# Rebalanced background modulation work and engine order across the FFN and attention handovers

A Trainium2 kernel in Tile, reviewed for correctness before it was run.

## The reference

~~~python
import jax, jax.numpy as jnp
from jax import lax
import numpy as np
D_MODEL = 2048
BATCH = 1
SEQ = 256
DEPTH = 2
N_A = DEPTH // 2
N_B = DEPTH - N_A
POOL_WINDOWS = (2, 4, 8, 16)
N_POOL_GROUPS = len(POOL_WINDOWS)
POOL_GROUP_DIM = D_MODEL // N_POOL_GROUPS
QK_NOPE_DIM = 128
QK_ROPE_DIM = 64
V_HEAD_DIM = 128
N_HEADS = D_MODEL // V_HEAD_DIM
KV_LORA_RANK = D_MODEL // 4
Q_LORA_RANK = ((1536 * D_MODEL // 7168 + 127) // 128) * 128
Q_HEAD_DIM = QK_NOPE_DIM + QK_ROPE_DIM
SM_SCALE = Q_HEAD_DIM ** -0.5
ROPE_THETA = 10000.0
Q_BLOCK = 128
FFN_DIM = ((8 * D_MODEL // 3 + 255) // 256) * 256
N_MOD = 6
EPS = 1e-6
kernel_name = "yoco_pool_mla_adaln_trunk"
def rmsnorm(x, g):
    x32 = x.astype(jnp.float32)
    y = x32 * lax.rsqrt(jnp.mean(x32 * x32, axis=-1, keepdims=True) + EPS)
    return (y * g.astype(jnp.float32)).astype(x.dtype)
def modulate(h, shift, scale):
    return h * (1.0 + scale[:, None, :]) + shift[:, None, :]
def rope_tables(positions):
    inv_freq = 1.0 / (ROPE_THETA ** (jnp.arange(0, QK_ROPE_DIM, 2, dtype=jnp.float32) / QK_ROPE_DIM))
    ang = positions.astype(jnp.float32)[..., None] * inv_freq
    return jnp.cos(ang), jnp.sin(ang)
def apply_rope(t, cos, sin):
    half = t.shape[-1] // 2
    t1, t2 = t[..., :half], t[..., half:]
    return jnp.concatenate([t1 * cos - t2 * sin, t2 * cos + t1 * sin], axis=-1).astype(t.dtype)
def pool_mixer(h, w_grp, scale):
    B, S, D = h.shape
    hf = h.astype(jnp.float32)
    csum = jnp.cumsum(hf, axis=1)
    t = jnp.arange(S)
    outs = []
    for g, w in enumerate(POOL_WINDOWS):
        lo, hi = g * POOL_GROUP_DIM, (g + 1) * POOL_GROUP_DIM
        cs = csum[..., lo:hi]
        lag = jnp.pad(cs, ((0, 0), (w, 0), (0, 0)))[:, :S]
        cnt = jnp.minimum(t + 1, w).astype(jnp.float32)[None, :, None]
        outs.append((cs - lag) / cnt - hf[..., lo:hi])
    d = jnp.stack(outs, axis=2).astype(h.dtype)
    y = jnp.einsum('bsgc,gcd->bsgd', d, w_grp).reshape(B, S, D)
    return y * scale
def swiglu(h, w_gate, w_up, w_down):
    return (jax.nn.silu(h @ w_gate) * (h @ w_up)) @ w_down
def shared_kv(h, w_dkv, kv_norm, w_uk, w_uv, w_kr, cos, sin):
    B, S, _ = h.shape
    ckv = rmsnorm(h @ w_dkv, kv_norm)
    k_nope = (ckv @ w_uk).reshape(B, S, N_HEADS, QK_NOPE_DIM)
    v = (ckv @ w_uv).reshape(B, S, N_HEADS, V_HEAD_DIM)
    k_rope = apply_rope(h @ w_kr, cos, sin)
    return k_nope, k_rope, v
def causal_mla_attention(q_nope, q_rope, k_nope, k_rope, v):
    B, S, H, _ = q_nope.shape
    nblk = S // Q_BLOCK
    key_idx = jnp.arange(S)
    def to_blocks(t):
        return jnp.moveaxis(t.reshape((B, nblk, Q_BLOCK) + t.shape[2:]), 1, 0)
    def one_block(args):
        qn, qr, blk = args
        s = (jnp.einsum('bqhd,bkhd->bhqk', qn, k_nope, preferred_element_type=jnp.float32)
             + jnp.einsum('bqhr,bkr->bhqk', qr, k_rope, preferred_element_type=jnp.float32))
        q_idx = blk * Q_BLOCK + jnp.arange(Q_BLOCK)
        mask = key_idx[None, :] <= q_idx[:, None]
        p = jax.nn.softmax(jnp.where(mask, s * SM_SCALE, -jnp.inf), axis=-1)
        return jnp.einsum('bhqk,bkhd->bqhd', p.astype(v.dtype), v)
    o = lax.map(one_block, (to_blocks(q_nope), to_blocks(q_rope), jnp.arange(nblk)))
    return jnp.moveaxis(o, 0, 1).reshape(B, S, H * V_HEAD_DIM)
def mla_mixer(h, kv, w_dq, q_norm, w_uq, w_o, cos, sin):
    B, S, _ = h.shape
    cq = rmsnorm(h @ w_dq, q_norm)
    q = (cq @ w_uq).reshape(B, S, N_HEADS, Q_HEAD_DIM)
    q_nope = q[..., :QK_NOPE_DIM]
    q_rope = apply_rope(q[..., QK_NOPE_DIM:], cos[:, :, None, :], sin[:, :, None, :])
    k_nope, k_rope, v = kv
    o = causal_mla_attention(q_nope, q_rope, k_nope, k_rope, v)
    return o @ w_o
def setup_inputs(seed: int = 0) -> dict:
    key = jax.random.key(seed)
    ks = jax.random.split(key, 32)
    f32 = jnp.float32
    def nrm(k, shape, std):
        return jax.random.normal(k, shape, f32) * std
    def gain(k, shape):
        return 1.0 + 0.02 * jax.random.normal(k, shape, f32)
    D, F, H = D_MODEL, FFN_DIM, N_HEADS
    positions = (jax.random.randint(ks[2], (BATCH, 1), 0, 1024, dtype=jnp.int32)
                 + jnp.arange(SEQ, dtype=jnp.int32)[None, :])
    return {
        "x": nrm(ks[0], (BATCH, SEQ, D), 1.0),
        "c": nrm(ks[1], (BATCH, D), 1.0),
        "positions": positions,
        "mod_w": nrm(ks[3], (DEPTH, D, N_MOD * D), 0.5 * D ** -0.5),
        "mod_b": nrm(ks[4], (DEPTH, N_MOD * D), 0.02),
        "norm_mix": gain(ks[5], (DEPTH, D)),
        "norm_ffn": gain(ks[6], (DEPTH, D)),
        "pool_w": nrm(ks[7], (N_A, N_POOL_GROUPS, POOL_GROUP_DIM, POOL_GROUP_DIM), POOL_GROUP_DIM ** -0.5),
        "pool_scale": gain(ks[8], (N_A, D)),
        "kv_mod_w": nrm(ks[9], (D, 2 * D), 0.5 * D ** -0.5),
        "kv_mod_b": nrm(ks[10], (2 * D,), 0.02),
        "kv_in_norm": gain(ks[11], (D,)),
        "w_dkv": nrm(ks[12], (D, KV_LORA_RANK), D ** -0.5),
        "kv_norm": gain(ks[13], (KV_LORA_RANK,)),
        "w_uk": nrm(ks[14], (KV_LORA_RANK, H * QK_NOPE_DIM), KV_LORA_RANK ** -0.5),
        "w_uv": nrm(ks[15], (KV_LORA_RANK, H * V_HEAD_DIM), KV_LORA_RANK ** -0.5),
        "w_kr": nrm(ks[16], (D, QK_ROPE_DIM), D ** -0.5),
        "w_dq": nrm(ks[17], (N_B, D, Q_LORA_RANK), D ** -0.5),
        "q_norm": gain(ks[18], (N_B, Q_LORA_RANK)),
        "w_uq": nrm(ks[19], (N_B, Q_LORA_RANK, H * Q_HEAD_DIM), Q_LORA_RANK ** -0.5),
        "w_o": nrm(ks[20], (N_B, H * V_HEAD_DIM, D), (H * V_HEAD_DIM) ** -0.5),
        "ffn_gate": nrm(ks[21], (DEPTH, D, F), D ** -0.5),
        "ffn_up": nrm(ks[22], (DEPTH, D, F), D ** -0.5),
        "ffn_down": nrm(ks[23], (DEPTH, F, D), F ** -0.5),
        "final_norm": gain(ks[24], (D,)),
    }
def reference(x, c, positions, mod_w, mod_b, norm_mix, norm_ffn, pool_w, pool_scale,
              kv_mod_w, kv_mod_b, kv_in_norm, w_dkv, kv_norm, w_uk, w_uv, w_kr,
              w_dq, q_norm, w_uq, w_o, ffn_gate, ffn_up, ffn_down, final_norm):
    cos, sin = rope_tables(positions)
    sc = jax.nn.silu(c)
    kv = None
    for i in range(DEPTH):
        shift_m, scale_m, gate_m, shift_f, scale_f, gate_f = jnp.split(sc @ mod_w[i] + mod_b[i], N_MOD, axis=-1)
        if i == N_A:
            kv_shift, kv_scale = jnp.split(sc @ kv_mod_w + kv_mod_b, 2, axis=-1)
            h_kv = modulate(rmsnorm(x, kv_in_norm), kv_shift, kv_scale)
            kv = shared_kv(h_kv, w_dkv, kv_norm, w_uk, w_uv, w_kr, cos, sin)
        h = modulate(rmsnorm(x, norm_mix[i]), shift_m, scale_m)
        if i < N_A:
            y = pool_mixer(h, pool_w[i], pool_scale[i])
        else:
            j = i - N_A
            y = mla_mixer(h, kv, w_dq[j], q_norm[j], w_uq[j], w_o[j], cos, sin)
        x = x + gate_m[:, None, :] * y
        h = modulate(rmsnorm(x, norm_ffn[i]), shift_f, scale_f)
        x = x + gate_f[:, None, :] * swiglu(h, ffn_gate[i], ffn_up[i], ffn_down[i])
    return rmsnorm(x, final_norm)
_drawn_inputs = setup_inputs
def setup_inputs(seed=0):
    import zlib
    import numpy as np
    out = dict(_drawn_inputs(seed))
    spreads = {}
    factors = {'norm_mix': 8.0,
     'norm_ffn': 6.677,
     'pool_scale': 8.0,
     'kv_mod_b': 8.0,
     'kv_in_norm': 26.648,
     'kv_norm': 33.003,
     'q_norm': 26.88,
     'final_norm': 8.107}
    for name, (base, spread) in spreads.items():
        noise = np.random.default_rng([zlib.crc32(name.encode()), seed]).standard_normal(out[name].shape)
        drawn = base * np.exp(spread * noise) if base else spread * noise
        out[name] = __import__('jax').numpy.asarray(drawn.astype(out[name].dtype))
    for name, factor in factors.items():
        out[name] = (out[name] * factor).astype(out[name].dtype)
    return out
~~~

## The kernel before

This version passed the check below.

Parts that the change does not touch are left out, as marked.

~~~python
from contextlib import ExitStack, nullcontext
import numpy as np
import concourse.bass as bass
import concourse.tile as tile
from concourse import mybir
from concourse._compat import with_exitstack
F32 = mybir.dt.float32
F32R = mybir.dt.float32r
I32 = mybir.dt.int32
BF16 = mybir.dt.bfloat16
AF = mybir.ActivationFunctionType
ALU = mybir.AluOpType
AX = mybir.AxisListType
P = 128
T = 256
NT = T // P
D = 2048
KD = D // P
CH = 512
ND = D // CH
F = 5632
NF = F // CH
DEPTH = 2
H = 16
NOPE = 128
ROPE = 64
HALF = ROPE // 2
QH = NOPE + ROPE
LORA = 512
KL = LORA // P
KO = H * NOPE // CH
SCALE = QH ** -0.5
EPS = 1e-6
WINDOWS = (2, 4, 8, 16)
NEG = -1e30
MAGIC = 12582912.0
STRIP = 32
NSTRIP = P // STRIP
C_ID = 0
C_MASK = C_ID + P
C_FREQ = C_MASK + P
C_SIGN = C_FREQ + 1
C_SEL = C_SIGN + 1
C_PAIR = C_SEL + NSTRIP
C_SHORT = C_PAIR + 2
SHORT = max(WINDOWS)
C_END = C_SHORT + len(WINDOWS) * SHORT
BAND_W = T + P
FFN_STEPS = "p0 p1 t0 p2 t1 p3 t2 p4 p5 d0 t3 t4 p6 t5 d1 p7 t6 p8 t7 p9 t8 d2 p10 t9 t10 d3".split()
GROUPS = ([0, 1, 2], [3, 4, 5], [6, 7, 8], [9, 10])
BEGUN = 6
ASIDE = 5
FFN0_UNITS, MLA_UNITS, HEAD_UNITS, WO_UNITS, FFN1_UNITS = 95, 4, 16, 8, 60
KNOWN = (1, 3, 5, 7, 9, 10, 11, 12)
LATE, MLA_LATE, WO_LATE = 3, 5, 3
V_C, V_NM, V_NF, V_KVIN, V_KVN, V_QN, V_PS, V_B, V_KB, V_END = 0, 16, 48, 80, 96, 100, 104, 120, 312, 344
def shape_constants():
    con = np.zeros((P, C_END), np.float32)
    con[:, C_ID:C_ID + P] = np.eye(P, dtype=np.float32)
    q = np.arange(P)
    con[:, C_MASK:C_MASK + P] = np.where(q[None, :] <= q[:, None], 0.0, NEG)
    freq = (10000.0 ** (-np.arange(0, ROPE, 2, dtype=np.float64) / ROPE)).astype(np.float32)
    con[:, C_FREQ] = freq[q % HALF]
    con[:, C_SIGN] = np.where(q % ROPE < HALF, -1.0, 1.0)
    for i in range(NSTRIP):
        con[i * STRIP, C_SEL + i] = 1.0
        con[i * STRIP, C_PAIR + i % 2] = 1.0
    for g, w in enumerate(WINDOWS):
        cnt = np.arange(1, w + 1).astype(np.float32)
        con[:, C_SHORT + g * SHORT:C_SHORT + g * SHORT + w] = w * (np.float32(1.0) / cnt)
    return con
@with_exitstack
def tile_trunk(ctx: ExitStack, tc: tile.TileContext, a: dict, out: bass.AP):
    nc = tc.nc
    sync, act, dve, pe, pool = nc.sync, nc.scalar, nc.vector, nc.tensor, nc.gpsimd
    const = ctx.enter_context(tc.tile_pool(name="const", bufs=1))
    work = ctx.enter_context(tc.tile_pool(name="work", bufs=1))
    psum = ctx.enter_context(tc.tile_pool(name="psum", bufs=8, space=bass.MemoryType.PSUM))
    dram = ctx.enter_context(tc.tile_pool(name="dram", bufs=1, space=bass.MemoryType.DRAM))
# ... lines 80 to 83 left out
    def raw_t(shape, dt=F32):
        return work.tile(shape, dt, tag="raw", bufs=6, name=nm("raw"))
    def hl_t(shape, dt=F32R):
        return work.tile(shape, dt, tag="hl", bufs=6, name=nm("hl"))
    def act_t(shape, dt=F32R):
        return work.tile(shape, dt, tag="act", bufs=8, name=nm("act"))
    def t2k(shape, dt=F32):
        return work.tile(shape, dt, tag="t2k", bufs=7, name=nm("t2k"))
    def small(shape, dt=F32, bufs=4):
        return work.tile(shape, dt, tag="sm", bufs=bufs, name=nm("sm"))
    def gate_t(shape, dt=F32):
        return work.tile(shape, dt, tag="gate", bufs=1, name=nm("gate"))
    def ps_t():
        return psum.tile([P, CH], F32, tag="ps", name=nm("ps"))
    x = const.tile([P, NT, D], F32, name="x")
    xn = [act_t([P, D], F32) for _ in range(NT)]
    con = const.tile([P, C_END], F32, name="con")
    ident = con[:, C_ID:C_ID + P]
    mask = con[:, C_MASK:C_MASK + P]
    vcol = const.tile([P, V_END], F32, name="vcol")
# ... lines 104 to 107 left out
    def load_ahead():
        kt = len(ahead)
        ahead.append(raw_t([P, 1, NSTRIP, CH]))
        sync.dma_start(ahead[kt].rearrange("p k i n -> p (k i n)"), a["mod_w"][0, kt * P:(kt + 1) * P, :D])
# ... lines 112 to 119 left out
    load_ahead()
    band = hl_t([P, len(WINDOWS), BAND_W], F32)
    lag_int, lag = t2k([P, T], I32), t2k([P, T])
    pool.iota(lag_int, pattern=[[1, T]], base=0, channel_multiplier=-1)
    load_ahead()
    ones = const.tile([P, P], F32, name="ones")
    pool.memset(ones, 1.0)
    mhalf = const.tile([P, NT], F32, name="mhalf")
    pool.memset(mhalf, -0.5)
    s_strip = const.tile([P, KD, STRIP], F32, name="s_strip")
    one_strip = const.tile([P, STRIP], F32, name="one_strip")
    bcol = const.tile([P, 5, KD], F32, name="bcol")
    gm_col = const.tile([P, KD], F32, name="gm_col")
    ps_col = vcol[:, V_PS:V_PS + KD]
    s_col = const.tile([P, KD], F32, name="s_col")
    s_row = const.tile([P, D], F32, name="s_row")
    pool.memset(s_strip, 0.0)
    pool.memset(one_strip, 0.0)
    pool.memset(one_strip[:, 0:1], 1.0)
    act.activation(s_col, vcol[:, V_C:V_C + KD], AF.Silu)
    dve.tensor_copy(s_strip[:, :, 0], s_col)
# ... lines 141 to 153 left out
    cols = const.tile([P, 10, KD], F32, name="cols")
    class Part:
        def __init__(self, w, tiles, done):
            self.w, self.tiles, self.done, self.n = w, tiles, done, 0
        def unit(self):
            if self.n == 0:
                self.sums = work.tile([P, KD], F32, tag="sums", bufs=3, name=nm("sums"))
# ... lines 161 to 167 left out
    class Strips:
# ... lines 169 to 178 left out
        def use(self, r):
# ... lines 180 to 192 left out
            if self.kt == KD:
                self.done(self.columns())
        def sum(self, weights, r, last):
            first = self.bank is None
            if first:
# ... lines 198 to 221 left out
    def gate_to(name, first):
        col = cols[:, C_SM0, :]
        row = dram.tile([KD, P], F32, name=nm("row"))
# ... lines 225 to 236 left out
    L_TILES = 6 * KD
# ... lines 238 to 251 left out
    held = [False]
    def hold():
        held[0] = True
    def release(left, units):
        held[0] = False
        goal[0], credit[0] = left, 0.0
        rate[0] = (len(background) - left) / units
    def tick():
        credit[0] += rate[0]
        while credit[0] >= 1.0 and not held[0]:
            credit[0] -= 1.0
            if len(background) > goal[0]:
                pump(1)
    def plan(left, units):
        pump(len(background) - goal[0])
        goal[0], credit[0] = left, 0.0
        rate[0] = (len(background) - left) / units if units else 0.0
    def flush(*ins):
        if not ins:
            while pending:
                pending.pop(0)[1]()
            return
        todo = [f for wait, f in pending if wait == 0]
        pending[:] = [(wait - 1, f) for wait, f in pending if wait]
        with ExitStack() as queue:
            for i in ins:
                queue.enter_context(tc.issue_after(i.ins))
            for f in todo:
                f()
    def split(r, shape):
# ... lines 282 to 297 left out
    def w_early(src):
        early[repr(src)] = w_unit(src)
    def proj_unit(banks, t_, hi, lo, first, last, toks=range(NT)):
        for part in [[tok] for tok in toks] if last else [toks]:
            order = [(w, i, k, tok) for w, i in ((hi, 0), (hi, 1), (lo, 0)) for k in range(KL) for tok in part]
            for n, (w, i, k, tok) in enumerate(order):
                pe.matmul(banks[tok], lhsT=t_[:, i, k, tok * P:(tok + 1) * P], rhs=w[:, k, :],
                          start=first and n < len(part), stop=last and n >= len(order) - len(part))
    def products(bank, t_, hi, lo, tok, first, last, swapped=False):
        parts = ((hi, 0), (lo, 0), (hi, 1)) if swapped else ((hi, 0), (hi, 1), (lo, 0))
        order = [(w, i, k) for w, i in parts for k in range(KL)]
        def product(n, w, i, k):
            pe.matmul(bank, lhsT=t_[:, i, k, tok * P:(tok + 1) * P], rhs=w[:, k, :], start=first and n == 0,
                      stop=last and n == len(order) - 1)
        return [lambda n=n, o=o: product(n, *o) for n, o in enumerate(order)]
    def proj(src, tiles):
        banks = [ps_t() for _ in range(NT)]
        for u in range(len(tiles)):
            hi, lo = w_unit(src[u])
            proj_unit(banks, tiles[u], hi, lo, u == 0, u == len(tiles) - 1)
        return banks
    ssq = [None]
    def stat_start():
        ssq[0] = work.tile([P, NT, ND], F32, tag="ssq", bufs=2, name=nm("ssq"))
    def stat_piece(tok, j, src=None):
        junk = work.tile([P, CH], BF16, tag="junk", bufs=1, name=nm("junk"))
        src = x[:, tok, :] if src is None else src
        act.activation(junk, src[:, j * CH:(j + 1) * CH], AF.Square, accum_out=ssq[0][:, tok, j:j + 1])
    def rsqrt_mean(dst, ss, n):
        v = small([P, NT])
        dve.tensor_scalar(out=v, in0=ss, scalar1=1.0 / n, scalar2=EPS, op0=ALU.mult, op1=ALU.add)
        pool.tensor_tensor(out=dst, in0=v, in1=mhalf, op=ALU.pow)
    def stat_finish():
        with tc.high_priority(offset=2000):
            ss = small([P, NT])
            dve.tensor_reduce(out=ss, in_=ssq[0], axis=AX.X, op=ALU.add)
            rstd = work.tile([P, NT], F32, tag="rstd", bufs=2, name=nm("rstd"))
            rsqrt_mean(rstd, ss, D)
        return rstd
    def run(*lists):
        for fs in lists:
            for f in fs:
                f()
    ordered = {mybir.EngineType.PE, mybir.EngineType.Activation, mybir.EngineType.DVE}
    class Handover:
        def __init__(self, old, banks, piece, blocks, c_scale, c_shift):
# ... lines 344 to 346 left out
            self.rstd = work.tile([P, NT], F32, tag="rstd", bufs=2, name=nm("rstd"))
            self.turned = {}
        def old(self, tok):
            return [f for n, (t_, hi, lo, first) in enumerate(self.old_units)
                    for f in products(self.banks[tok], t_, hi, lo, tok, first, n == len(self.old_units) - 1)]
        def start(self):
            dve.tensor_reduce(out=self.rest, in_=ssq[0][:, :, :ND - 1], axis=AX.X, op=ALU.add)
            dve.tensor_scalar(out=self.rest, in0=self.rest, scalar1=1.0 / D, scalar2=EPS, op0=ALU.mult, op1=ALU.add)
        def norm(self, tok):
            v = small([P, 1])
            dve.scalar_tensor_tensor(out=v, in0=ssq[0][:, tok, ND - 1:], scalar=1.0 / D, in1=self.rest[:, tok:tok + 1],
                                     op0=ALU.mult, op1=ALU.add)
            pool.tensor_tensor(out=self.rstd[:, tok:tok + 1], in0=v, in1=mhalf[:, 0:1], op=ALU.pow)
        def scale(self, tok, j):
            self.turned[tok, j] = t2k([P, CH]), ps_t().rearrange("p (k t) -> p k t", k=KL), t2k([P, KL, P])
            (dve if j == 0 else pool).tensor_scalar(out=self.turned[tok, j][0], in0=x[:, tok, j * CH:(j + 1) * CH],
                                                    scalar1=self.rstd[:, tok:tok + 1], scalar2=None, op0=ALU.mult)
        def turn(self, tok, j):
            xr, pt, _ = self.turned[tok, j]
            for k in range(KL):
                pe.transpose(pt[:, k, :], xr[:, k * P:(k + 1) * P], ident)
        def cols(self, j):
            return [[cols[:, i, j * KL + k:j * KL + k + 1] for i in self.columns] for k in range(KL)]
        def upper(self, tok, j):
            for k, (by, plus) in enumerate(self.cols(j)):
                hid_ins[0] = act.activation(self.hT[j][:, 0, k, tok * P:(tok + 1) * P], self.turned[tok, j][1][:, k, :],
                                            AF.Identity, scale=by, bias=plus)
        def whole(self, tok, j, engine):
            _, pt, full = self.turned[tok, j]
            for k, (by, plus) in enumerate(self.cols(j)):
                if engine is dve:
                    dve.tensor_scalar(out=full[:, k, :], in0=pt[:, k, :], scalar1=by, scalar2=plus, op0=ALU.mult, op1=ALU.add)
                else:
                    hid_ins[0] = act.activation(full[:, k, :], pt[:, k, :], AF.Identity, scale=by, bias=plus)
        def lower(self, tok, j):
            ts_ = slice(tok * P, (tok + 1) * P)
            mod_ins[0] = dve.tensor_tensor(out=self.hT[j][:, 1, :, ts_], in0=self.turned[tok, j][2],
                                           in1=self.hT[j][:, 0, :, ts_].bitcast(F32), op=ALU.subtract)
        def new(self, banks, j, hi, lo, tok, first):
# ... lines 386 to 391 left out
    def split_upper(w):
        hid_ins[0] = act.activation(w[1], w[0], AF.Copy)
    def split_lower(w, ks=slice(0, KL)):
        dve.tensor_tensor(out=w[2][:, ks], in0=w[0][:, ks], in1=w[1][:, ks].bitcast(F32), op=ALU.subtract)
    def scaled(rstd, j, engine=None):
        pieces = []
        for tok in range(NT):
            xr = t2k([P, CH])
            piece, scale = x[:, tok, j * CH:(j + 1) * CH], rstd[:, tok:tok + 1]
            if engine:
                engine.tensor_scalar(out=xr, in0=piece, scalar1=scale, scalar2=None, op0=ALU.mult)
# ... lines 403 to 435 left out
    def stat_finish_of(tok):
        with urgent():
            ss, rstd = small([P, 1]), small([P, 1])
            dve.tensor_reduce(out=ss, in_=ssq[0][:, tok], axis=AX.X, op=ALU.add)
            v = small([P, 1])
            dve.tensor_scalar(out=v, in0=ss, scalar1=1.0 / D, scalar2=EPS, op0=ALU.mult, op1=ALU.add)
            pool.tensor_tensor(out=rstd, in0=v, in1=mhalf[:, 0:1], op=ALU.pow)
        return rstd
    aside = {}
    def stream_aside(l):
        if l == 0:
            return
        aside[l] = dram.tile([P, NT, D], F32, name=nm("aside"))
        with tc.issue_after(w_load[0].ins):
            sync.dma_start(aside[l], x)
    class StreamEnd:
# ... lines 452 to 481 left out
        def section(self, bank, tok, hs):
# ... lines 483 to 485 left out
            junk = work.tile([P, CH], BF16, tag="junk", bufs=1, name=nm("junk"))
# ... lines 487 to 493 left out
        def finish_fast(self, tok):
            rstd = small([P, 1])
            pool.tensor_tensor(out=rstd, in0=self.rest, in1=mhalf[:, 0:1], op=ALU.pow)
            part = self.parts[tok]
            cuts = ((dve, 0, 4), (act, 4, 8), (dve, 8, 12), (act, 12, 14), (dve, 14, 16))
            for engine, a_, b_ in cuts:
                piece = part[:, a_ * P:b_ * P]
                if engine is act:
                    act.activation(piece, piece, AF.Copy, scale=rstd)
                else:
                    dve.tensor_scalar(out=piece, in0=piece, scalar1=rstd, scalar2=None, op0=ALU.mult)
            for j in range(ND):
                js = slice(j * CH, (j + 1) * CH)
                sync.dma_start(out[0, tok * P:(tok + 1) * P, js], part[:, js])
        def finish(self, tok):
            rstd = stat_finish_of(tok)
            for half in range(2):
                part = self.parts[tok][:, half * D // 2:(half + 1) * D // 2]
                if half == 0:
                    act.activation(part, part, AF.Copy, scale=rstd)
                else:
                    dve.tensor_scalar(out=part, in0=part, scalar1=rstd, scalar2=None, op0=ALU.mult)
                sync.dma_start(out[0, tok * P:(tok + 1) * P, half * D // 2:(half + 1) * D // 2], part)
    def add_gated(bank, g, tok, j):
# ... lines 518 to 523 left out
    GATE, UP = range(2)
    def ffn_weights(l):
        return a["ffn_gate"][l], a["ffn_up"][l], a["ffn_down"][l]
    class Begun:
        def __init__(self, w, c, held):
            self.w, self.c, self.held, self.part = w[:, c], c, held, None
        def block(self, j, t_):
            if not self.held or j == 0:
                self.banks = [ps_t() for _ in range(NT)]
            hi, lo = w_unit(self.w[j])
            ends = not self.held
            proj_unit(self.banks, t_, hi, lo, ends or j == 0, ends or j == ND - 1)
            if not self.held:
                pending.append((0, lambda banks=self.banks: self.gather(banks, j)))
# ... lines 538 to 548 left out
    def begin(l, chunks, held):
        begun = {}
        for c in chunks:
            begun[c] = [Begun(w, c, c in held) for w in ffn_weights(l)[:2]]
            if c not in held:
                shape = [P, 2, NT, CH]
                both = gate_t(shape) if c == 1 else act_t(shape, F32)
                for i in range(2):
                    begun[c][i].part = both[:, i]
        return begun
    def ffn(l, hT, gate_name, begun, then):
        wd = ffn_weights(l)[2]
        mids, nat = {}, {}
        def project(c, which):
            if c in begun:
                begun[c][which].block(ND - 1, hT[ND - 1])
                return begun[c][which].result()
            return proj(ffn_weights(l)[which][:, c], hT)
        def transposed(c):
# ... lines 568 to 573 left out
                ts_ = slice(tok * P, (tok + 1) * P)
                act.activation(m[:, 0, :, ts_], v, AF.Copy)
                dve.tensor_tensor(out=m[:, 1, :, ts_], in0=v, in1=m[:, 0, :, ts_].bitcast(F32), op=ALU.subtract)
            mids[c] = m
        stream_end = []
        def down(i):
            g = GROUPS[i]
            last = g[-1] == NF - 1
            if last:
                stat_start()
                end = stream_end[0]
                end.start(gates[gate_name])
            for j in range(ND):
                js = slice(j * CH, (j + 1) * CH)
                banks = [ps_t() for _ in range(NT)]
                if last and j == ND - 1:
                    hold()
                if last and j == ND - 1:
                    weights = [w_unit(wd[c, j]) for c in g]
                    if l < DEPTH - 1:
                        then([(mids[c], hi, lo, c == g[0]) for c, (hi, lo) in zip(g, weights)], banks,
                             lambda tok: end.piece(banks[tok], tok, j))
                        continue
                    for tok in range(NT):
                        ends = tok == NT - 1
                        if not ends:
                            for c, (hi, lo) in zip(g, weights):
                                proj_unit(banks, mids[c], hi, lo, c == g[0], c == g[-1], (tok,))
                            end.piece(banks[tok], tok, j)
                            end.finish(tok)
                            end.rest_of(tok + 1)
# ... lines 605 to 607 left out
                        for bank, hs in ((banks[tok], slice(0, CH - P)), (ps_t(), slice(CH - P, CH))):
                            for n, (m, w, i, k) in enumerate(order):
                                pe.matmul(bank[:, :hs.stop - hs.start], lhsT=m[:, i, k, tok * P:(tok + 1) * P],
                                          rhs=w[:, k, hs], start=n == 0, stop=n == len(order) - 1)
                            end.section(bank, tok, hs)
                        end.finish_fast(tok)
# ... lines 614 to 617 left out
                for tok in range(NT):
                    if last:
                        end.piece(banks[tok], tok, j)
                    elif i == 0:
# ... lines 622 to 643 left out
    cos_t = const.tile([P, T], F32, name="cos_t")
    sin_t = const.tile([P, T], F32, name="sin_t")
# ... lines 646 to 685 left out
    krT = const.tile([P, 2, T], F32, name="krT")
# ... lines 687 to 693 left out
    def start_ffn(l, first, ahead, hidden, late):
        begun = begin(l, range(BEGUN), (0,))
        hT = [first(begun[0])] if l == DEPTH - 1 else [first]
        with tc.issue_after(mod_ins[0].ins), tc.issue_after(hid_ins[0].ins) if hid_ins[0] else nullcontext():
            for j in range(ND - 1):
                if l == 0 and j == 1:
                    for tok in range(NT):
                        sync.dma_start(aside[0][:, tok], back[tok])
                todo = KD // 2 if j + 1 >= ND - late else 0
                for n, (c, which) in enumerate((c, w) for c in begun for w in (GATE, UP)):
                    if n == 2 * len(begun) - 1:
                        hT.append(hidden(j + 1, pieces))
                    if l == 0 or j > 0 or c > 0:
                        begun[c][which].block(j, hT[j])
                    if n == 2 * len(begun) - 5:
                        pieces = ahead(j + 1)
                    if todo:
                        pump(1)
                        todo -= 1
                pump(todo)
        return hT, begun
    def with_bias(dst, v, i, factor=None):
        kt = slice(0, v.shape[1] * KL)
        col = lambda t_: t_[:, kt].rearrange("p (i b) -> p i b", b=KL)
        dve.tensor_tensor(out=col(dst), in0=v, in1=col(bcol[:, i]), op=ALU.add)
        if factor is not None:
            dve.tensor_tensor(out=col(dst), in0=col(dst), in1=col(factor), op=ALU.mult)
    def block_cols(v):
        with_bias(cols[:, C_SF0, :], v[:, 0:1], 3)
        with_bias(cols[:, C_AF0, :], v[:, 1:2], 4)
    shift = Strips(0, False, lambda v: with_bias(cols[:, C_SM0, :], v, 0))
    scale = Strips(1, False, lambda v: with_bias(cols[:, C_AM0, :], v, 1, vcol[:, V_NM:V_NM + KD]))
# ... lines 726 to 739 left out
    def pool_half(g, h2):
        if h2 == 0:
            norm[g] = []
            for tok in range(NT):
                n_ = t2k([P, CH])
                dve.tensor_scalar(out=n_, in0=xn[tok][:, g * CH:(g + 1) * CH], scalar1=rstd[:, tok:tok + 1], scalar2=None,
                                  op0=ALU.mult)
                norm[g].append(n_)
# ... lines 748 to 784 left out
    def mix_in(g):
        for h2 in range(2):
# ... lines 787 to 793 left out
            else:
                sq = t2k([P, 2, T])
                act.activation(sq, pair, AF.Square)
                late.append(lambda sq=sq: dve.tensor_tensor(out=squares, in0=squares, in1=sq, op=ALU.add))
                if len(late) > 1:
                    late.pop(0)()
    late = []
# ... lines 801 to 850 left out
    units = [shift] * KD + [scale] * KD + [gate] * KD + [block] * (KD // 2)
    n_mix, n_block = 2 * KD, 3 * KD
    then(0, vectors)
    for g in range(ND):
# ... lines 855 to 859 left out
    for g in range(ND):
        then(n_mix - 8 + 2 * g, load_pool_w, g)
        then(n_mix - 1 + 3 * g - (g > 0), pool_modulate, g)
        for q in range(4):
            then(n_mix + 1 + 4 * g + q, pool_product, g, q)
    for n, f, *args in ((-1, mix_in, 0), (-1, mix_in, 1), (0, turn_back, 0), (0, mix_in, 2), (1, turn_back, 1),
                        (1, mix_in, 3), (1, square_sums), (2, turn_back, 2), (4, norm_sums),
# ... lines 867 to 869 left out
    with tc.manual_schedule():
        flat_all = hl_t([P, len(WINDOWS), T], F32)
        pool_all = [act_t([P, 2, KL, T], F32) for _ in range(2)]
        back = [t_.rearrange("p g k t -> p (g k t)") for t_ in pool_all]
        stat_start()
        for tok in range(NT):
            for j in range(ND):
                stat_piece(tok, j, xn[tok])
        rstd = stat_finish()
        for n, part in enumerate(units):
            if n == n_block - 1:
                squares, diag, total, rstd_x1 = t2k([P, 2, T]), t2k([P, NT, P]), ps_t(), small([P, NT])
            if n < len(ahead):
                part.use(ahead[n])
            else:
                part.unit()
            for f, args in after.get(n, ()):
                f(*args)
        first = halves_T(0, first[0])
    aside[0] = dram.tile([P, NT, D], F32, name=nm("aside"))
    for j in range(1, ND):
        sf_block(0, j, C_SF0, C_AF0)
    mod_part(0, 5, gate_to, "ffn0")
    kv_part(0, shift_to, C_SKV)
    kv_part(1, scale_to, C_AKV, V_KVIN)
    mod_part(1, 0, shift_to, C_SM1)
    mod_part(1, 1, scale_to, C_AM1, V_NM + KD)
    mod_part(1, 2, gate_to, "mla")
    for j in range(ND):
        sf_block(1, j, C_SF1, C_AF1)
    mod_part(1, 5, gate_to, "ffn1")
    n_ffn1, n_blocks, n_mix = KD, KD // 2, KD
    n_late = n_ffn1 + LATE * n_blocks
    n_all = n_ffn1 + ND * n_blocks + n_mix
    hT, begun = start_ffn(0, first, hidden_T, lambda j, parts: halves_T(j, parts), ND - 1)
    plan(n_all + MLA_LATE, FFN0_UNITS)
    hkv, rstd, ckv = None, None, []
    def dkv(j):
        return a["w_dkv"][j, 0]
    def then_attention(old, banks, piece):
        nonlocal hkv, rstd
        ckv.extend(ps_t() for _ in range(NT))
        h = Handover(old, banks, piece, 2, C_AKV, C_SKV)
        hkv, rstd = h.hT, h.rstd
        w = [w_load_of(dkv(j)) for j in range(2)]
        split_upper(w[0])
        run(h.old(0))
        h.start()
        h.piece(0)
        h.norm(0)
        split_upper(w[1])
        h.scale(0, 0)
        h.scale(0, 1)
        split_lower(w[0])
        fs = h.old(1)
        run(fs[:-KL])
        h.turn(0, 0)
        run(fs[-KL:])
        h.upper(0, 0)
        h.whole(0, 0, act)
        h.piece(1)
        h.lower(0, 0)
        h.norm(1)
        (a0, b0), (a1, b1) = ([h.new(ckv, j, *w[j][1:], tok, j == 0) for j in range(2)] for tok in range(NT))
        run(a0[0])
        h.turn(0, 1)
        h.upper(0, 1)
        run(a0[1], a0[2], b0[0])
        split_lower(w[1], slice(0, 2))
        h.scale(1, 0)
        h.scale(1, 1)
        split_lower(w[1], slice(2, KL))
        run(b0[1][:2])
        h.turn(1, 0)
        h.upper(1, 0)
        run(b0[1][2:], a1[0], a1[1])
        h.whole(0, 1, act)
        h.whole(1, 0, dve)
        h.lower(1, 0)
        h.lower(0, 1)
        h.turn(1, 1)
        h.upper(1, 1)
        run(b0[2], a1[2], b1[0], b1[1])
        h.whole(1, 1, dve)
        h.lower(1, 1)
        run(b1[2])
        pieces = [scaled(rstd, j, pool) for j in range(2, ND)]
        for j in range(2, ND):
            w_ = w_load_of(dkv(j))
            if j == 2:
                wkr = raw_t([P, KD, ROPE])
                sync.dma_start(wkr, a["w_kr"].rearrange("(k p) n -> p k n", p=P))
            pts = turned_pieces(pieces[j - 2])
            split_upper(w_)
            t_ = act_t([P, 2, KL, T])
            full = [t2k([P, 2, T]) for _ in range(2)]
            columns = [[cols[:, i, j * KL + k:j * KL + k + 1] for i in (C_AKV, C_SKV)] for k in range(KL)]
            for k, (by, plus) in enumerate(columns):
                act.activation(t_[:, 0, k, :], pts[k // 2][:, k % 2, :], AF.Identity, scale=by, bias=plus)
            split_lower(w_)
            for k, (by, plus) in enumerate(columns):
                src, dst = pts[k // 2][:, k % 2, :], full[k // 2][:, k % 2, :]
# ... lines 972 to 979 left out
            for i, part in ((0, w_[1]), (0, w_[2]), (1, w_[1])):
                for k, tok in [(k, tok) for k in range(KL) for tok in range(NT)] if i == 0 else                         [(k, tok) for tok in range(NT) for k in range(KL)]:
                    pe.matmul(ckv[tok], lhsT=t_[:, i, k, tok * P:(tok + 1) * P], rhs=part[:, k, :], start=False,
                              stop=j == ND - 1 and i == 1 and k == KL - 1)
        wkr_h, wkr_l = hl_t([P, KD, 2, ROPE]), hl_t([P, KD, 2, ROPE])
        for i in range(2):
# ... lines 986 to 988 left out
        def key_part(n):
            w_, i = sums[n]
            for k in range(KD):
                pe.matmul(krb[:, :T], lhsT=w_[:, k].rearrange("p i n -> p (i n)"), rhs=hkv[k // KL][:, i, k % KL, :],
                          start=n + k == 0, stop=n == 2 and k == KD - 1)
        end = Latent(ckv, V_KVN)
        key_part(0)
# ... lines 996 to 1004 left out
        split_upper(w_)
        split_lower(w_)
        early[repr(src)] = w_[1:]
        end.turn()
        key_part(2)
        return end.halves(), rope_start(krb[:, :T])
    class Latent:
        def __init__(self, banks, g):
            self.banks, self.g, self.nat, self.pts = banks, g, [], []
        def norm(self, tok):
            junk = work.tile([P, CH], BF16, tag="junk", bufs=1, name=nm("junk"))
            ss, v, r, n_ = small([P, 1]), small([P, 1]), small([P, 1]), t2k([P, CH])
            act.activation(junk, self.banks[tok], AF.Square, accum_out=ss)
            dve.tensor_scalar(out=v, in0=ss, scalar1=1.0 / LORA, scalar2=EPS, op0=ALU.mult, op1=ALU.add)
            pool.tensor_tensor(out=r, in0=v, in1=mhalf[:, 0:1], op=ALU.pow)
            dve.tensor_scalar(out=n_, in0=self.banks[tok], scalar1=r, scalar2=None, op0=ALU.mult)
            self.nat.append(n_)
# ... lines 1022 to 1037 left out
    ckvT = kr_t = None
    ffn(0, hT, "ffn0", begun, then_attention_ordered)
    KG = 4
    def keys_values(g, between=None):
# ... lines 1042 to 1052 left out
    def head_T(dst, n, wh, wl, t_):
        for h0 in range(0, n, 2):
# ... lines 1055 to 1058 left out
            act.activation(dst[:, h0:h0 + 2, :], pt, AF.Copy)
    release(n_all, MLA_UNITS)
    behind.append(mod_ins[0].ins)
    with tc.issue_after(mod_ins[0].ins):
        kv = [keys_values(0)]
    hmx = []
    pieces = scaled(rstd, 0)
    def hidden_q():
        nonlocal pieces
        pts = turned_pieces(pieces)
        if len(hmx) < ND - 1:
            pieces = scaled(rstd, len(hmx) + 1)
        hmx.append(modulated(pts, len(hmx), C_AM1, C_SM1))
    def last_of_background():
        plan(n_all, 0)
        behind.clear()
        hidden_q()
    for g in range(1, H // KG - 1):
        kv.append(keys_values(g, last_of_background if g == H // KG - 2 else None))
    hidden_q()
    pool.memset(krT, 0.0)
    rope_end(kr_t, [(slice(0, ROPE), krT[0:ROPE, 0, :]), (slice(ROPE, P), krT[ROPE:P, 1, :])])
    plan(n_all - n_mix - WO_LATE, HEAD_UNITS)
    cq = [ps_t() for _ in range(NT)]
    for j in range(ND):
        if len(hmx) < ND:
            hidden_q()
        hi, lo = w_unit(a["w_dq"][j, 0])
        proj_unit(cq, hmx[j], hi, lo, j == 0, j == ND - 1)
    end, cqT = Latent(cq, V_QN), []
    for tok in range(NT):
        end.norm(tok)
    def query_latent():
        end.turn()
        cqT.append(end.halves())
    kv.append(keys_values(H // KG - 1, query_latent))
    cqT = cqT[0]
    HG = 2
# ... lines 1097 to 1133 left out
    def probabilities(o, h):
# ... lines 1135 to 1156 left out
        return s_
    def turned(s_):
        pp = ps_t()
        for b in range(3):
# ... lines 1161 to 1166 left out
        pe.matmul(ob[:, h, :], lhsT=o.v[:, 0, hs], rhs=pT[:, 0:T], start=True, stop=False)
        pe.matmul(ob[:, h, P:T], lhsT=o.v[:, 1, hs], rhs=pT[:, T:3 * P], start=False, stop=True)
    q_mem = [None]
    oT = []
    def output(g, o, probs):
        if g % 2 == 0:
            oT.append(act_t([P, 2, KL, T]))
        ob = ps_t().rearrange("p (h t) -> p h t", h=HG)
        for h in range(HG):
            weighted(o, probs[h], ob, h)
        hs = slice((g % 2) * HG, (g % 2 + 1) * HG)
        act.activation(oT[-1][:, 0, hs, :], ob, AF.Copy)
        dve.tensor_tensor(out=oT[-1][:, 1, hs, :], in0=ob, in1=oT[-1][:, 0, hs, :].bitcast(F32), op=ALU.subtract)
    pairs = H // HG
    act.activation(small([P, 1]), ones[:, 0:1], AF.Exp)
    hold()
    heads = [project_heads(g) for g in range(2)]
    for o in heads:
        o.finish()
    release(n_all - n_mix - WO_LATE, HEAD_UNITS - 8)
    w_o, ob = a["w_o"], []
    def output_unit(u):
        if not ob:
            ob.extend(ps_t() for _ in range(NT))
        hi, lo = w_unit(w_o[u, 0])
        proj_unit(ob, oT[u], hi, lo, u == 0, u == KO - 1)
    late = None
    for g in range(pairs + 1):
        if g < pairs:
            probs = [probabilities(heads[g], h) for h in range(HG)]
        if g == pairs - 1:
            output_unit(0)
        if late:
            turn = [turned(s_) for s_ in late]
        if g + 2 < pairs:
            heads.append(project_heads(g + 2))
# ... lines 1203 to 1208 left out
        late = probs
    plan(n_late, WO_UNITS)
    stat_start()
    for j in range(ND - 1):
# ... lines 1213 to 1216 left out
        if j == ND - 2:
            plan(n_late, 0)
        flush()
        for tok in range(NT):
            add_gated(ob[tok], gates["mla"], tok, j)
    rstd = None
    def first(pair):
        nonlocal rstd
        banks, units = [ps_t() for _ in range(NT)], []
        for u in range(KO):
# ... lines 1227 to 1234 left out
        h = Handover(units, banks, lambda tok: add_gated(banks[tok], gates["mla"], tok, ND - 1), 1, C_AF1, C_SF1)
        rstd = h.rstd
        with tc.manual_schedule(engines=ordered):
            early_w, late_w = (w_load_of(b.w[0]) for b in pair)
            split_upper(early_w)
            split_lower(early_w)
            run(h.old(0))
            h.start()
            h.piece(0)
            h.norm(0)
            split_upper(late_w)
            h.scale(0, 0)
            split_lower(late_w)
            fs = h.old(1)
            run(fs[:-KL])
            h.turn(0, 0)
            run(fs[-KL:])
            h.upper(0, 0)
            h.whole(0, 0, act)
# ... lines 1254 to 1256 left out
            (g0, u0), (g1, u1) = ([h.new(b.banks, 0, *w[1:], tok, True) for b, w in zip(pair, (early_w, late_w))]
                                  for tok in range(NT))
            run(g0[0], g0[1], u0[0], g0[2], u0[1])
            h.scale(1, 0)
            h.turn(1, 0)
            run(u0[2])
            h.upper(1, 0)
            h.whole(1, 0, act)
            h.lower(1, 0)
            run(g1[0], g1[1], u1[0], u1[1], g1[2], u1[2])
        return h.hT[0]
    hT, begun = start_ffn(1, first, lambda j: scaled(rstd, j),
                          lambda j, pieces: modulated(turned_pieces(pieces), j, C_AF1, C_SF1), LATE)
    plan(0, FFN1_UNITS)
    ffn(1, hT, "ffn1", begun, lambda: None)
def units(w):
    k, n = w.shape
# ... lines 1274 to 1292 left out
def kernel(**inputs):
# ... lines 1294 to 1298 left out
    for name, v in [*laid_out(inputs).items(), ("con", con)]:
        v = np.ascontiguousarray(v)
        arrays[f"in_{name}_dram"] = v
        aps[name] = nc.dram_tensor(f"in_{name}_dram", v.shape, mybir.dt.from_np(v.dtype), kind="ExternalInput").ap()
    out = nc.dram_tensor("out_0_dram", (1, T, D), F32, kind="ExternalOutput").ap()
# ... lines 1304 to 1308 left out
~~~

## The change

The change shortens the handovers between the first FFN, the attention block and the second FFN. The attention gate's modulation columns are now computed during the first FFN and the key/value stage, so the head stage carries no background work. Background units are held back one column block earlier at the end of an FFN, and at the start of an FFN they are moved behind the first projections. In the ordered handover, the second scaling goes from GpSimd to VectorE, one weight split comes earlier, and two groups of products swap places so that the engines wait less.

~~~diff
--- before.py
+++ after.py
@@ -49,11 +49,11 @@
 FFN_STEPS = "p0 p1 t0 p2 t1 p3 t2 p4 p5 d0 t3 t4 p6 t5 d1 p7 t6 p8 t7 p9 t8 d2 p10 t9 t10 d3".split()
 GROUPS = ([0, 1, 2], [3, 4, 5], [6, 7, 8], [9, 10])
 BEGUN = 6
 ASIDE = 5
-FFN0_UNITS, MLA_UNITS, HEAD_UNITS, WO_UNITS, FFN1_UNITS = 95, 4, 16, 8, 60
+FFN0_UNITS, MLA_UNITS, WO_UNITS, FFN1_UNITS = 94, 4, 9, 60
 KNOWN = (1, 3, 5, 7, 9, 10, 11, 12)
-LATE, MLA_LATE, WO_LATE = 3, 5, 3
+LATE, MLA_LATE = 3, 5
 V_C, V_NM, V_NF, V_KVIN, V_KVN, V_QN, V_PS, V_B, V_KB, V_END = 0, 16, 48, 80, 96, 100, 104, 120, 312, 344
 def shape_constants():
     con = np.zeros((P, C_END), np.float32)
     con[:, C_ID:C_ID + P] = np.eye(P, dtype=np.float32)
@@ -358,10 +358,10 @@
                                      op0=ALU.mult, op1=ALU.add)
             pool.tensor_tensor(out=self.rstd[:, tok:tok + 1], in0=v, in1=mhalf[:, 0:1], op=ALU.pow)
         def scale(self, tok, j):
             self.turned[tok, j] = t2k([P, CH]), ps_t().rearrange("p (k t) -> p k t", k=KL), t2k([P, KL, P])
-            (dve if j == 0 else pool).tensor_scalar(out=self.turned[tok, j][0], in0=x[:, tok, j * CH:(j + 1) * CH],
-                                                    scalar1=self.rstd[:, tok:tok + 1], scalar2=None, op0=ALU.mult)
+            dve.tensor_scalar(out=self.turned[tok, j][0], in0=x[:, tok, j * CH:(j + 1) * CH],
+                              scalar1=self.rstd[:, tok:tok + 1], scalar2=None, op0=ALU.mult)
         def turn(self, tok, j):
             xr, pt, _ = self.turned[tok, j]
             for k in range(KL):
                 pe.transpose(pt[:, k, :], xr[:, k * P:(k + 1) * P], ident)
@@ -585,9 +585,9 @@
                 end.start(gates[gate_name])
             for j in range(ND):
                 js = slice(j * CH, (j + 1) * CH)
                 banks = [ps_t() for _ in range(NT)]
-                if last and j == ND - 1:
+                if last and j == ND - 2:
                     hold()
                 if last and j == ND - 1:
                     weights = [w_unit(wd[c, j]) for c in g]
                     if l < DEPTH - 1:
@@ -706,9 +706,9 @@
                     if l == 0 or j > 0 or c > 0:
                         begun[c][which].block(j, hT[j])
                     if n == 2 * len(begun) - 5:
                         pieces = ahead(j + 1)
-                    if todo:
+                    if todo and (j > 0 or n >= 2 * len(begun) - todo):
                         pump(1)
                         todo -= 1
                 pump(todo)
         return hT, begun
@@ -897,11 +897,11 @@
     mod_part(1, 2, gate_to, "mla")
     for j in range(ND):
         sf_block(1, j, C_SF1, C_AF1)
     mod_part(1, 5, gate_to, "ffn1")
-    n_ffn1, n_blocks, n_mix = KD, KD // 2, KD
+    n_ffn1, n_blocks = KD, KD // 2
     n_late = n_ffn1 + LATE * n_blocks
-    n_all = n_ffn1 + ND * n_blocks + n_mix
+    n_all = n_ffn1 + ND * n_blocks
     hT, begun = start_ffn(0, first, hidden_T, lambda j, parts: halves_T(j, parts), ND - 1)
     plan(n_all + MLA_LATE, FFN0_UNITS)
     hkv, rstd, ckv = None, None, []
     def dkv(j):
@@ -912,16 +912,16 @@
         h = Handover(old, banks, piece, 2, C_AKV, C_SKV)
         hkv, rstd = h.hT, h.rstd
         w = [w_load_of(dkv(j)) for j in range(2)]
         split_upper(w[0])
+        split_lower(w[0])
         run(h.old(0))
         h.start()
         h.piece(0)
         h.norm(0)
         split_upper(w[1])
         h.scale(0, 0)
         h.scale(0, 1)
-        split_lower(w[0])
         fs = h.old(1)
         run(fs[:-KL])
         h.turn(0, 0)
         run(fs[-KL:])
@@ -948,9 +948,9 @@
         h.lower(1, 0)
         h.lower(0, 1)
         h.turn(1, 1)
         h.upper(1, 1)
-        run(b0[2], a1[2], b1[0], b1[1])
+        run(a1[2], b0[2], b1[0], b1[1])
         h.whole(1, 1, dve)
         h.lower(1, 1)
         run(b1[2])
         pieces = [scaled(rstd, j, pool) for j in range(2, ND)]
@@ -1077,9 +1077,8 @@
         kv.append(keys_values(g, last_of_background if g == H // KG - 2 else None))
     hidden_q()
     pool.memset(krT, 0.0)
     rope_end(kr_t, [(slice(0, ROPE), krT[0:ROPE, 0, :]), (slice(ROPE, P), krT[ROPE:P, 1, :])])
-    plan(n_all - n_mix - WO_LATE, HEAD_UNITS)
     cq = [ps_t() for _ in range(NT)]
     for j in range(ND):
         if len(hmx) < ND:
             hidden_q()
@@ -1178,13 +1177,11 @@
         act.activation(oT[-1][:, 0, hs, :], ob, AF.Copy)
         dve.tensor_tensor(out=oT[-1][:, 1, hs, :], in0=ob, in1=oT[-1][:, 0, hs, :].bitcast(F32), op=ALU.subtract)
     pairs = H // HG
     act.activation(small([P, 1]), ones[:, 0:1], AF.Exp)
-    hold()
     heads = [project_heads(g) for g in range(2)]
     for o in heads:
         o.finish()
-    release(n_all - n_mix - WO_LATE, HEAD_UNITS - 8)
     w_o, ob = a["w_o"], []
     def output_unit(u):
         if not ob:
             ob.extend(ps_t() for _ in range(NT))
~~~

## The check

The check is the build for the chip, then a run in the instruction-level simulator with its race detector on. The run must end, and the outputs must be finite and agree with the reference within bounds. The ways it can end:

A. it passes
B. a data race: two accesses to the same memory (SBUF, PSUM or DRAM) that nothing orders, a PSUM bank conflict among them
C. a semaphore race: a wait that different increments can meet, or an increment or clear that is not ordered with a wait and can change what the wait sees
D. deadlock or hang: instructions wait on each other for ever, whether the build finds the cycle, the simulator stops, or the run times out
E. NaN or inf turns up in an output or on the way
F. wrong values: finite, but they differ from the reference by more than the check allows
G. a read of memory that was never written or still holds another tile's data, or an access out of bounds
H. the build refuses the kernel: no space, an operand or instruction that the hardware rules do not allow, or a check of the builder such as low-precision accumulation
I. the chip stops the program with an error

## The review, before the run

**Background pumping in `start_ffn` (least trusted).** `begun` has 6 chunks, so `n` runs 0..11 for each `j`.

- With `late` equal to 3 in both calls, `todo = KD // 2` is 8 at j = 0, 1 and 2. That is exactly one `sf_block`, the shift and scale columns of chunk j+1.
- The consumer is `hT.append(hidden(j + 1, pieces))` at `n == 2 * len(begun) - 1`, which is n = 11. It stands at the top of the loop body, and `pump(1)` is at the bottom.
- Before the change, the pumps fell at n = 0..7. The block was therefore complete, with several w_units left for `flush`, before n = 11.
- The new test at j = 0 is `n >= 2 * len(begun) - todo`. With todo = 8 it opens at n = 4, and it then holds at n = 5, 6, ..., 11. The eighth pump lands at n = 11, after `hidden(1, pieces)` has been emitted in that same iteration.
- A Part calls `done` only once all its tiles are in, and a block counts as `n_blocks = KD // 2` units. When chunk 1 is modulated, only seven of the eight are emitted and the column writes are not.

No earlier write covers those columns. In layer 0, `block_cols` goes through `with_bias`, whose `kt = slice(0, v.shape[1] * KL)` fills only columns 0..3 of `C_SF0` and `C_AF0`. Chunk 1 reads columns 4..7. `cols` is a `const` tile with one buffer, so those bytes were never written.

Could the read sit in `ahead` rather than in `hidden`? In layer 0 `ahead` is `hidden_T`, called at n = 7. In the passing version that came before the eighth pump, so it cannot need the columns. `halves_T` at n = 11 must be the reader.

Could `tick` supply the missing unit? In layer 1, `plan(n_late, 0)` sets the rate to 0 with 40 units left, so the same hole appears there. In layer 0 no plan precedes `start_ffn` in the code shown.

Tile orders accesses by the order of the code. A read emitted before its write becomes a write-after-read and never waits for the data. ScalarE or VectorE then takes a NaN scale and bias, and chunk 1 of the hidden state becomes NaN. This is neither a race nor a deadlock.

**Counts of background work.** 168 units are queued, and `start_ffn(0)` takes 24, leaving 144.
- `plan(n_all + MLA_LATE, ...)` now stops at 48 + 5 = 53, so the "mla" gate cannot finish inside FFN0.
- That matters because `gate_t` has one buffer and `gates["ffn0"]` is read until the last `end.piece`. `release(n_all, MLA_UNITS)` comes after that, so the slot's order is safe.
- By `plan(n_all, 0)` in the third `keys_values` the gate is complete, long before `add_gated` reads it.
- `plan(n_late, WO_UNITS)` goes from 48 to 40, and the later `plan(n_late, 0)` takes any remainder.

**Earlier `hold()`.** It sits at `j == ND - 2` of the last group, which is two w_units earlier. Credit resets in `release`. In layer 1 the 16 remaining units are spread over 60 ticks and are finished by then. Safe.

**`hl` slots (6) in `then_attention`.** Four hold the last down weights. `w[0]` hi and lo now take the fifth and sixth.
- `split_upper(w[1])` waits for the first old hi tile, which is freed inside `h.old(1)`.
- The PE reaches that point without any later ScalarE instruction: `h.turn(0, 0)` needs only `scale(0, 0)`. No cycle.

**`scale` on VectorE.** Its inputs are `x` and `rstd`, both ready after `norm`. The output is a t2k tile, and few of the seven are live in the visible handover code. The move off GpSimd changes no values.

**`run(a1[2], b0[2], ...)`.** The two groups use different `ckv` banks, and each bank's start product is issued earlier. By the Trainium skill's PSUM page, products without the first flag only add where the bit is set, so the swap is harmless. It also follows VectorE's `lower(1, 0)`, `lower(0, 1)` order.

**Removed names.** Every visible use of `HEAD_UNITS`, `WO_LATE` and the second `n_mix` goes too.

The symptom should be NaN from never-written columns. The simulator may instead name it an uninitialised read.

Chances: A 14, B 1, C 1, D 4, E 45, F 3, G 30, H 1, I 1.

Forecast: E

## The result

The version read memory that it had not written, or went out of bounds.

~~~text
RuntimeError: Attempt to read data for sbuf tensor cols_106 (id: 28) accessed memory that's uninitialized
~~~

## The repair

A later version passed the same check. Against the failing version:

~~~diff
--- before.py
+++ after.py
@@ -701,19 +701,19 @@
                         sync.dma_start(aside[0][:, tok], back[tok])
                 todo = KD // 2 if j + 1 >= ND - late else 0
                 for n, (c, which) in enumerate((c, w) for c in begun for w in (GATE, UP)):
                     if n == 2 * len(begun) - 1:
                         hT.append(hidden(j + 1, pieces))
                     if l == 0 or j > 0 or c > 0:
                         begun[c][which].block(j, hT[j])
                     if n == 2 * len(begun) - 5:
                         pieces = ahead(j + 1)
-                    if todo and (j > 0 or n >= 2 * len(begun) - todo):
+                    if todo and (j > 0 or n + 2 >= 2 * len(begun) - todo):
                         pump(1)
                         todo -= 1
                 pump(todo)
         return hT, begun
     def with_bias(dst, v, i, factor=None):
         kt = slice(0, v.shape[1] * KL)
         col = lambda t_: t_[:, kt].rearrange("p (i b) -> p i b", b=KL)
         dve.tensor_tensor(out=col(dst), in0=v, in1=col(bcol[:, i]), op=ALU.add)
         if factor is not None:
~~~

## Why

The fault is the new condition in `start_ffn`: `if todo and (j > 0 or n >= 2 * len(begun) - todo):`. It lets the last unit of a modulation block be emitted after the code that reads the block's columns.

`begun` covers `range(BEGUN)`, six chunks with a gate and an up part each, so `n` runs 0 to 11 for each `j`. At j = 0, `todo` is `KD // 2` = 8 (late is 3 in both calls).

The threshold rises as `todo` falls. With todo = 8 it is 12 - 8 = 4, so the first pump is at n = 4. After that pump todo is 7 and the threshold is 5, and so on. The eight pumps fall at n = 4, 5, 6, 7, 8, 9, 10 and 11.

The consumer is `hT.append(hidden(j + 1, pieces))`, run at `n == 2 * len(begun) - 1`, which is n = 11. It stands at the top of the body, and `pump(1)` is at the bottom. So at n = 11 the reads for chunk 1 are emitted first and the eighth unit of its block second.

In layer 0 the queue begins with `for j in range(1, ND): sf_block(0, j, C_SF0, C_AF0)`, eight units per block, so these eight are chunk 1's. `hidden` is the lambda calling `halves_T(j, parts)`. The earlier write, `block_cols`, goes through `with_bias`, whose slice `v.shape[1] * KL` covers only chunk 0 (one group of four columns).

`cols` is a single const tile, and nothing else shown writes chunk 1's columns before that point. Tile takes its dependencies from code order, so the read has no earlier write to wait for. The simulator stopped on it: "sbuf tensor cols_106 (id: 28) accessed memory that's uninitialized".

Before the change the test was only `if todo:`, which put the eight pumps at n = 0 to 7, well ahead of n = 11.

The repair changes one line, to `n + 2 >= 2 * len(begun) - todo`. The first pump is now at n = 2 (2 + 2 >= 12 - 8) and the eighth at n = 9. The block at n = 10 follows, and only then `hidden` at n = 11. This restores write before read, so it cures the fault rather than silencing the check.

The printed difference holds nothing else. The changed unit counts, the earlier `hold()`, `scale` on VectorE, the moved `split_lower(w[0])`, the swapped products and the dropped head-stage plan all stayed in the version that passed. With them in place the check passed, so none of them is the fault.

Three things are not settled:
- The message names `cols` but no column or reading instruction. Layer 0, chunk 1 is the earliest read that the arithmetic finds.
- Layer 1 has the same counts at j = 0 and reads `C_AF1` and `C_SF1` through `modulated`. The failing run does not show whether it got that far.
- The repair leaves one whole trip between the last pump and the read. Whether `n + 1`, with the last pump at n = 10, would suffice depends on when a finished Part's column write is emitted; its code is left out. Not run.

## On a chip

By the code, yes: the read is emitted before the write, so it does not wait for that write, and the chip would scale and shift chunk 1 with whatever bytes `cols` held. The result would probably be wrong without an error, though nothing shown says what those bytes would be, and no chip run is shown.

## The review in hindsight

The review named the cause but chose another letter: it forecast E, and the result is G. The step that decided the cause was the count: "The eighth pump lands at n = 11, after `hidden(1, pieces)` has been emitted in that same iteration." It then traced `block_cols` to show that columns 4 to 7 had no earlier write, and ruled out `ahead` as the reader.

The choice of letter went wrong at "ScalarE or VectorE then takes a NaN scale and bias". That assumed the simulator would let the read through and that the NaN would be what was reported. The review's own finding, "those bytes were never written", falls under the definition of G, and the first event is the read itself. Its closing line, "The simulator may instead name it an uninitialised read", was the right description, and G was given 30.

Its clearances of the other edits agree with the repair, which left all of them in place.

## What to carry to other kernels

When background work that produces an operand is moved later in a loop, list the trips on which each unit is emitted and compare the last one with the line that reads the result, including their order inside one loop body. A threshold of the form `n >= total - remaining` packs the units against the end of the loop, so check that it leaves room before the reader. With order taken from the code, a read emitted before its write does not wait for it, and if nothing wrote those bytes earlier, the simulator may stop at that read as uninitialised memory, as it did here.
